# A change to a kernel

A Trainium2 kernel in raw Bass. Each change is traced through the code before it is run; then its result is given, and at the end why.

## The inputs

From the reference program:

~~~python
D_MODEL = 1024
BATCH = 1
SEQ = 512
DEPTH = 2
DEC_BATCH = 8
DEC_SEQ = 8
PAST_LEN = 2048
PAGE_SIZE = 128
N_HEADS = 16
HEAD_DIM = D_MODEL // N_HEADS
KV_HEADS = 2
GROUP = N_HEADS // KV_HEADS
IDX_HEADS = 8
IDX_DIM = 64
TOPK_MAX = 256
WINDOW = 128
N_BUCKETS = 32
MAX_DISTANCE = 128
D_FF = 2688
RMS_EPS = 1e-6
Q_BLOCK = 128
N_A_LAYERS = (DEPTH + 1) // 2
N_B_LAYERS = DEPTH // 2
QW = N_HEADS * HEAD_DIM
KVW = KV_HEADS * HEAD_DIM
A_SPLITS = (QW, QW + KVW, QW + 2 * KVW, QW + 2 * KVW + IDX_HEADS * IDX_DIM,
            QW + 2 * KVW + IDX_HEADS * IDX_DIM + IDX_DIM)
A_IN = A_SPLITS[-1] + IDX_HEADS
B_SPLITS = (QW, QW + KVW)
B_IN = QW + 2 * KVW
NEG = float(np.finfo(np.float32).min)
kernel_name = 'hybrid_dsa_swa_macaron_step'
_drawn_inputs = setup_inputs
def setup_inputs(seed: int = 0) -> dict:
    key = jax.random.key(seed)
    ks = jax.random.split(key, 18)
    n_pages = PAST_LEN // PAGE_SIZE
    n_pool = (5 * DEC_BATCH * n_pages) // 4
    def nrm(k, shape, scale=1.0):
        return jax.random.normal(k, shape, jnp.float32) * scale
    page_table = jax.random.permutation(ks[5], n_pool)[:DEC_BATCH * n_pages].reshape(DEC_BATCH, n_pages).astype(jnp.int32)
    return {
        'x_prompt': nrm(ks[0], (BATCH, SEQ, D_MODEL)),
        'x_sample': nrm(ks[1], (DEC_BATCH, DEC_SEQ, D_MODEL)),
        'cache_kv': nrm(ks[2], (N_A_LAYERS, n_pool, PAGE_SIZE, 2, KV_HEADS, HEAD_DIM)),
        'cache_idx': nrm(ks[3], (N_A_LAYERS, n_pool, PAGE_SIZE, IDX_DIM)),
        'state_win_kv': nrm(ks[4], (N_B_LAYERS, DEC_BATCH, WINDOW, 2, KV_HEADS, HEAD_DIM)),
        'page_table': page_table,
        'rel_bias': nrm(ks[6], (N_BUCKETS, N_HEADS), 0.5),
        'ffn_norm': 1.0 + nrm(ks[7], (DEPTH, 2, D_MODEL), 0.1),
        'ffn_w_gate': nrm(ks[8], (DEPTH, 2, D_MODEL, D_FF), D_MODEL ** -0.5),
        'ffn_w_up': nrm(ks[9], (DEPTH, 2, D_MODEL, D_FF), D_MODEL ** -0.5),
        'ffn_w_down': nrm(ks[10], (DEPTH, 2, D_FF, D_MODEL), D_FF ** -0.5),
        'mix_norm': 1.0 + nrm(ks[11], (DEPTH, D_MODEL), 0.1),
        'a_w_in': nrm(ks[12], (N_A_LAYERS, D_MODEL, A_IN), D_MODEL ** -0.5),
        'a_w_out': nrm(ks[13], (N_A_LAYERS, QW, D_MODEL), QW ** -0.5),
        'b_w_in': nrm(ks[14], (N_B_LAYERS, D_MODEL, B_IN), D_MODEL ** -0.5),
        'b_w_out': nrm(ks[15], (N_B_LAYERS, QW, D_MODEL), QW ** -0.5),
        'b_sinks': nrm(ks[16], (N_B_LAYERS, N_HEADS)),
        'final_norm': 1.0 + nrm(ks[17], (D_MODEL,), 0.1),
    }
def setup_inputs(seed=0):
    import zlib
    import numpy as np
    out = dict(_drawn_inputs(seed))
    spreads = {}
    factors = {'b_sinks': 5.248}
    for name, (base, spread) in spreads.items():
        noise = np.random.default_rng([zlib.crc32(name.encode()), seed]).standard_normal(out[name].shape)
        drawn = base * np.exp(spread * noise) if base else spread * noise
        out[name] = jnp.asarray(drawn.astype(out[name].dtype))
    for name, factor in factors.items():
        out[name] = (out[name] * factor).astype(out[name].dtype)
    return out
~~~

## The kernel

This version passes the check below. Parts that the changes do not touch are left out, as marked.

~~~python
import math
from contextlib import ExitStack
import concourse.bass as bass
import numpy as np
from concourse import mybir
F32 = mybir.dt.float32
F32R = mybir.dt.float32r
BF16 = mybir.dt.bfloat16
ALU = mybir.AluOpType
ACT = mybir.ActivationFunctionType
AX = mybir.AxisListType.X
P = 128
D = 1024
ND = D // P
SEQ = 512
NQT = SEQ // P
NB, NT = 8, 8
NS = NB * NT
TOK = SEQ + NS
HALF = TOK // 2
NTT = -(-TOK // P)
FF = 2688
NF = FF // P
HEADS, HD, KVH = 16, 64, 2
GRP = HEADS // KVH
IH, IDIM = 8, 64
# ... lines 27 to 38 left out
NBUCK, MAXD = 32, 128
GW = 3 * P
SKEW = HEADS * GW
# ... lines 42 to 44 left out
RING = 3
DB = NF // RING
GU_CHUNKS, DN_CHUNKS = 2 * NF, ND * RING
A_CHUNKS, B_CHUNKS = 1 + IH // 2 + 2 + GRP, 2 + GRP
def layout():
    at, chunk, acc, event = {}, 0, 0, 1
    for name, chunks, accs, events in (
# ... lines 52 to 55 left out
        chunk, acc, event = chunk + chunks, acc + accs, event + events
    return at
class Steps:
    def __init__(self, eng, sem):
        self.eng, self.sem, self.n, self.i, self.per = eng, sem, 0, None, 0
    def mark(self, ins):
        ins.then_inc(self.sem, 1)
        self.n += 1
    def settle(self):
        self.eng.wait_ge(self.sem, self.n if self.i is None else self.i * self.per + self.n)
# ... lines 66 to 69 left out
        self.i, self.per, self.first = i, per, self.n
# ... lines 71 to 161 left out
def bass_hybrid_step(nc, io):
    at = layout()
    ctx = ExitStack()
    with ctx:
        def sb(c, name, shape, dt=F32):
            return c.enter_context(nc.sbuf_tensor(name, shape, dt))
        def sem(name):
            return ctx.enter_context(nc.semaphore(name))
        X = sb(ctx, "X", [P, ND, TOK])
        XH = sb(ctx, "XH", [P, ND, TOK], F32R)
        XL = sb(ctx, "XL", [P, ND, TOK], F32R)
# ... lines 173 to 175 left out
        ssum = sb(ctx, "ssum", [P, TOK])
        sq = sb(ctx, "sq", [P, TOK])
        ident = sb(ctx, "ident", [P, P])
        identb = sb(ctx, "identb", [P, P], BF16)
        ones = sb(ctx, "ones", [P, P])
        gains = sb(ctx, "gains", [P, 7 * ND])
        warm = sb(ctx, "warm", [P, 4])
        with ExitStack() as c:
            GH = sb(c, "GH", [P, NF, TOK], F32R)
            GL = sb(c, "GL", [P, NF, TOK], F32R)
            gs = sb(c, "gs", [P, 2, TOK])
            us = sb(c, "us", [P, TOK])
        with ExitStack() as c:
            xtok = sb(c, "xtok", [P, NTT, D])
            grows = sb(c, "grows", [7 * ND, P])
            tabx = sb(c, "tabx", [NBUCK + 1, HEADS])
            coef = sb(c, "coef", [NBUCK + 1, GW])
            gvec = sb(c, "gvec", [HEADS, GW])
        mixers = {L: mixer_memory(sb, L) for L in "AB"}
        psum = ctx.enter_context(nc.psum_tensor("psum", [P, 8, SEQ], F32))
        bank = [psum[:, k, :] for k in range(8)]
# ... lines 197 to 208 stand in the diff
        gain_ps, gain_set, g_ps, g_set, g_out = (sem("gain_ps"), sem("gain_set"), sem("g_ps"), sem("g_set"),
                                                 sem("g_out"))
        identb_in, kscr_in = sem("identb_in"), sem("kscr_in")
# ... lines 212 to 217 stand in the diff
            "kict_ps", "kic_set", "dots_ps", "r_set", "r_usedS", "r_usedP", "s_evac", "kvt_ps", "kvt_sb",
            "vnew_ps", "vnew_sb", "qbd_set", "pmask_set", "maskS_set", "selb_in", "qk_ps", "nm_set", "p_set",
            "pt_ps", "pt_evac", "pv_ps", "es_in", "es_set", "o_evac", "ot_ps", "ot_evac", "kv_in", "kv_in0",
            "kv_in1", "kv_in2", "ktS_ps", "ktS_evac", "qkS_ps", "nmS_set", "psS_set", "ptS_ps", "ptS_evac",
            "ptnS_evac", "pvS_ps", "esS_in", "esS_set", "osS_set", "otS_ps", "otS_evac", "cm_used")} for L in "AB"}
        MS["A"].update({k: sem(k + "A") for k in ("lists_set", "lists_in")})
        def used(n):
            return n + 1 + RING
        def over(name):
            n = dict(ffn=GU_CHUNKS + DN_CHUNKS, inA=A_CHUNKS, inB=B_CHUNKS, out=ND)
            return used(at[name][0] + n[name if name in n else name[:3]] - 1)
        def gh_base(name):
            return NF * int(name[3]) + 1
        norm_of = {0: 0, 1: 4, 2: 1, 3: 2, 4: 5, 5: 3}
        STAT = PS[3]
        def halves(ap):
            return ap.rearrange("p (h t) -> p h t", h=2)
        def gain(n, d):
            return gains[:, n * ND + d:n * ND + d + 1]
        def acc(k):
            return PS[k % RING][:, :, 0:HALF]
        block = ctx.enter_context(nc.Block())
        @block.sync
        def _(sp):
            def chunk(n, i, per, parts):
                s = n % RING
                sp.wait_ge(w_split, n + 1 + per * i)
                for dst, src in parts(WST[s]):
                    sp.dma_start(dst, src).then_inc(stage_in[s], 16)
            def cols(w, c0, width=P):
                v = w.rearrange("(b p) n -> p b n", p=P)
                def parts(st):
                    d = st[:, 0:ND * width].rearrange("p (b c) -> p b c", b=ND)
                    return [(d[h * 64:h * 64 + 64], v[h * 64:h * 64 + 64, :, bass.ds(c0, width)]) for h in range(2)]
                return parts
            def cols_of_group(w, g):
                v = w.rearrange("(b p) n -> p b n", p=P)
                def parts(st):
                    d = st[:, :].rearrange("p (b n c) -> p b n c", b=ND, n=KVH)
                    return [(d[:, :, n], v[:, :, (n * GRP + g) * HD:(n * GRP + g + 1) * HD]) for n in range(KVH)]
                return parts
            def ffn(name, l, s):
# ... lines 260 to 269 stand in the diff
                v = wd.rearrange("(q b p) n -> q p b n", q=RING, p=P)
                with sp.Fori(0, ND) as i:
                    for q in range(RING):
                        def parts(st):
                            d = st[:, 0:DB * P].rearrange("p (b c) -> p b c", b=DB)
                            return [(d[h * 64:h * 64 + 64], v[q, h * 64:h * 64 + 64, :, bass.ds(i * P, P)])
                                    for h in range(2)]
                        chunk(n0 + GU_CHUNKS + q, i, RING, parts)
            def project_out(name, w, first, last):
                n0 = at[name][0]
# ... lines 280 to 294 left out
            def kist(b):
                ms = MS["A"]
                if b == 0:
                    sp.wait_ge(kscr_in, 16 * NB * NPG)
                if b < 2:
                    sp.wait_ge(w_used, over("ffn0"))
                else:
                    sp.wait_ge(ms["kict_ps"], 2 * (b - 1))
                sp.dma_start(mixers["A"]["kist"][:, b % 2],
                             kscr[b * NPG:(b + 1) * NPG, :].rearrange("j (k d) -> k j d", d=IDIM))\
                  .then_inc(ms[f"kist_in{b % 2}"], 16)
            def kv_pages(b):
                ms = MS["A"]
                if b == 0:
                    sp.wait_ge(ms["pmask_set"], NQT - 1)
                elif b == 1:
                    sp.wait_ge(ms["ot_evac"], 2 * NQT)
                elif b == 2:
                    sp.wait_ge(ms["maskS_set"], 1)
                else:
                    sp.wait_ge(ms["pvS_ps"], b - KV_SLOTS + 1)
                for j, page in enumerate(pages_of(b)):
# ... lines 317 to 322 stand in the diff
            o_qi = QW + 2 * KVW
            todo = [cols(w, o_qi + IH * IDIM, IDIM + IH)] + [cols(w, o_qi + c * P) for c in range(IH // 2)]
            todo += [cols(w, QW), cols(w, QW + KVW)] + [cols_of_group(w, g) for g in range(GRP)]
            for c, parts in enumerate(todo):
                chunk(n0 + c, 0, 0, parts)
# ... lines 328 to 330 left out
            project_out("outA", io["a_w_out"][0], 0, RING)
            for b in range(NB):
                kv_pages(b)
            project_out("outA", io["a_w_out"][0], RING, ND)
# ... lines 335 to 343 left out
        def _(pool):
            pool.memset(warm[:, 0:1], 0.0).then_inc(w_split, RING)
            pool.memset(warm[:, 1:2], 0.0).then_inc(w_used, RING)
            pool.memset(warm[:, 2:3], 0.0).then_inc(acc_evac, RING)
            pool.memset(warm[:, 3:4], 0.0).then_inc(gh_ready, 1)
            pool.dma_start(identb[:, :], io["c_ident"]).then_inc(identb_in, 16)
            def split(n, i, per, width):
                s = n % RING
                k = 0 if i is None else per * i
                pool.wait_ge(stage_in[s], 32 * (n // RING + 1) + (0 if i is None else 32 * (per // RING) * i))
                pool.wait_ge(w_used, n + 1 + k)
                if i is not None:
                    pool.sem_inc(carried, 1)
                nc.gpsimd.tensor_copy(WSP[s][:, 0, 0:width], WST[s][:, 0:width]).then_inc(w_hi, 1)
                pool.wait_ge(w_hi, n + 1 + k)
                nc.gpsimd.tensor_tensor(WSP[s][:, 1, 0:width], WST[s][:, 0:width],
                                        WSP[s][:, 0, 0:width].bitcast(F32), ALU.subtract).then_inc(w_split, 1)
            def ffn(name):
                n0 = at[name][0]
# ... lines 363 to 369 left out
            pool.wait_ge(w_used, over("ffn0"))
# ... lines 371 to 376 left out
            for dst, src in ((slice(0, NS), slice(NS, P)), (slice(NS, P), slice(0, NS))):
                pool.dma_start(lists[dst, 1, :], lists[src, 0, :]).then_inc(MS["A"]["lists_in"], 16)
# ... lines 379 to 384 left out
            for t in range(ND):
                split(at["outB"][0] + t, None, 0, ND * P)
            ffn("ffn3")
        @block.tensor
        def _(pe):
            mm = nc.tensor.matmul
            def mm3(out, slot, b, width, H, L, first, last):
                w = WSP[slot]
                for k, (part, x) in enumerate(((0, H), (0, L), (1, H))):
                    for h in range(2):
# ... lines 395 to 417 stand in the diff
                pe.wait_ge(acc_evac, aend - 1 + RING)
                with pe.Fori(0, ND // 2) as i:
                    for j in range(2):
                        pe.wait_ge(x_upd, 8 * e + j - 1 + 2 * i)
                        for q in range(RING):
                            n = n0 + GU_CHUNKS + j * RING + q
                            pe.wait_ge(w_split, n + 1 + RING + 2 * RING * i)
                            pe.wait_ge(gh_ready, gh_base(name) + DB * (q + 1))
                            for b in range(DB):
                                ins = mm3(acc(aend + j), n % RING, b, P, GH[:, q * DB + b, :], GL[:, q * DB + b, :],
                                          q == 0 and b == 0, q == RING - 1 and b == DB - 1)
                            ins.then_inc(w_used, 1)
            def project_out(name, aend):
                n0, _, e = at[name]
                for t in range(ND):
                    n = n0 + t
                    if t > 1:
                        pe.wait_ge(x_upd, 8 * e + t - 1)
# ... lines 436 to 441 stand in the diff
                for t in range(NTT):
                    w = min(P, TOK - t * P)
                    if t > 1:
                        pe.wait_ge(ms["kvt_sb"], t - 1)
                    bk = bank[6 + t % 2]
                    nc.tensor.transpose(bk[0:w, 0:P], m["kT"][:, t * P:t * P + w], ident[:, :])
                    nc.tensor.transpose(bk[0:w, P:2 * P], m["vT"][:, t * P:t * P + w], ident[:, :])\
                        .then_inc(ms["kvt_ps"], 1)
                for h in range(2):
                    pe.wait_ge(ms["kvt_sb"], NTT - 1 + h)
                    bk = bank[6 + (NTT + h) % 2]
# ... lines 453 to 457 left out
            def prompt_attention(L, m, ms, aend):
                units = [(i, g) for i in range(NQT) for g in range(GRP)]
                pe.wait_ge(acc_evac, aend + RING)
                pe.wait_ge(ms["kvt_sb"], NTT)
# ... lines 462 to 511 left out
            def paged_sample_attention(m, ms):
# ... lines 513 to 567 left out
                def outputs_transposed(b):
                    pe.wait_ge(ms["osS_set"], b + 1)
                    nc.tensor.transpose(bank[7][:, P:2 * P], m["os"][:, :], ident[:, :]).then_inc(ms["otS_ps"], 1)
# ... lines 571 to 625 left out
            def indexer(m, ms, a0):
# ... lines 627 to 630 left out
                pe.wait_ge(acc_evac, a0 + 3 + RING)
# ... lines 632 to 663 left out
                for i in range(1, NQT):
                    for h in range(IH):
                        pe.wait_ge(ms["r_set"], u - 1)
                        s = slice(h % 2 * IDIM, (h % 2 + 1) * IDIM)
                        mm(bank[6 + u % 2][:, 0:(i + 1) * P], m["qiT"][s, h // 2, i * P:(i + 1) * P],
                           m["kiT"][s, 0:(i + 1) * P], start=True, stop=True).then_inc(ms["dots_ps"], 1)
                        u += 1
                pe.wait_ge(ms["r_set"], u)
            pe.wait_ge(const_in, 16 * N_CONST)
            pe.wait_ge(ones_set, 1)
# ... lines 674 to 696 stand in the diff
                            if b:
                                pe.wait_ge(ms["kic_set"], 2 * b - 1 + h)
                            for k in range(4):
                                ins = nc.tensor.transpose(
                                    bank[6 + h][:, k * P:(k + 1) * P],
                                    m["kist"][:, b % 2, 8 * h + 2 * k:8 * h + 2 * k + 2, :], ident[:, :])
                            ins.then_inc(ms["kict_ps"], 1)
            pe.wait_ge(ms["kic_set"], 2 * NB)
            for t in range(NTT):
                w = min(P, TOK - t * P)
                nc.tensor.transpose(bank[6][0:w, t * 72:t * 72 + IDIM], m["kiT"][0:IDIM, t * P:t * P + w],
                                    ident[0:IDIM, 0:IDIM])
                ins = nc.tensor.transpose(bank[6][0:w, t * 72 + IDIM:(t + 1) * 72],
# ... lines 710 to 715 left out
            indexer(m, ms, a0)
            c = 1 + IH // 2
            pe.wait_ge(ms["s_evac"], 5)
            for c in range(c, c + 3):
                project(n0 + c, a0 + c, None, 0, P)
            mixer_new_rows(m, ms, a0 + c, 6)
            for c in range(c + 1, A_CHUNKS):
                project(n0 + c, a0 + c, None, 0, P)
            aend = a0 + A_CHUNKS
            prompt_attention("A", m, ms, aend)
            paged_sample_attention(m, ms)
            project_out("outA", aend)
            ffn("ffn1")
# ... lines 729 to 739 stand in the diff
            aend = a0 + B_CHUNKS
            prompt_attention("B", m, ms, aend)
            window_sample_attention(m, ms)
            project_out("outB", aend)
            ffn("ffn3")
            pe.wait_ge(x_upd, 8 * 7)
            statistics(6)
            for t in range(NTT):
                w = min(P, TOK - t * P)
                for h in range(2):
# ... lines 750 to 753 left out
                    for c in range(4):
                        ins = nc.tensor.transpose(PS[k % 3][0:w, 0, c * P:(c + 1) * P], X[:, 4 * h + c, t * P:t * P + w],
                                                  ident[:, :])
                    ins.then_inc(fin_ps, 1)
        @block.scalar
# ... lines 759 to 778 stand in the diff
            def ffn(name):
                n0, a0, e = at[name]
                root(e - 1)
                with act.Fori(0, NF // RING) as i:
                    for j in range(RING):
                        act.wait_ge(acc_evac, RING + a0 + 2 * j + 1 + 2 * RING * i)
                        fn(gs[:, j % 2, :], gs[:, j % 2, :], ACT.Silu).then_inc(silu_done, 1)
            def copy_rows(m, ms, L):
                for t in range(NTT):
                    w = min(P, TOK - t * P)
                    act.wait_ge(ms["kvt_ps"], t + 1)
                    fn(m["kvtok"][0:w, t, :], bank[6 + t % 2][0:w, 0:2 * KVW], ACT.Copy).then_inc(ms["kvt_sb"], 1)
                for h in range(2):
                    act.wait_ge(ms["vnew_ps"], h + 1)
                    fn(m["vnew"][:, 4 * h:4 * h + 4, :],
                       bank[6 + (NTT + h) % 2][0:NT, :].rearrange("t (b c) -> t b c", b=4), ACT.Copy)\
# ... lines 795 to 801 stand in the diff
                for h in range(HEADS):
                    act.dma_start(m["biasS"][h * NT:(h + 1) * NT, :],
                                  bass.AP(tensor=gscr, offset=h * GW + P - 1, ap=[[SKEW, NT], [1, NEAR]]))\
                        .then_inc(ms["strip_in"], 16)
            def prompt_attention(L, m, ms):
# ... lines 807 to 818 left out
                for u, (i, g) in enumerate(units):
# ... lines 820 to 828 left out
                    if L == "B" and g == GRP - 1:
                        act.wait_ge(ms["es_in"], i + 1)
                        fn(m["es"][:, :, :], m["es"][:, :, :], ACT.Exp).then_inc(ms["es_set"], 1)
# ... lines 832 to 855 left out
            def window_sample_attention(m, ms):
                for half in range(2):
                    act.wait_ge(ms["ktS_ps"], half + 1)
                    fn(m["KT"][:, half * HALF_B:(half + 1) * HALF_B, :].rearrange("p b k -> p (b k)"),
                       bank[3 + half][:, :], ACT.Copy).then_inc(ms["ktS_evac"], 1)
                for k, group in enumerate(LOGIT_GROUPS):
                    act.wait_ge(ms["nmS_set"], k + 1)
                    for c, b in enumerate(group):
                        fn(m["ps"][:, b, :], bank[k][:, c * NEAR:(c + 1) * NEAR], ACT.Exp,
                           bias=m["nmS"][:, b:b + 1], accum_out=m["rsS"][:, b:b + 1]).then_inc(ms["psS_set"], 1)
                act.wait_ge(ms["esS_in"], 1)
                fn(m["esS"][:, :], m["esS"][:, :], ACT.Exp).then_inc(ms["esS_set"], 1)
                for half in range(2):
# ... lines 869 to 879 stand in the diff
                act.dma_start(xtok[0:src.shape[0], t, :], src).then_inc(x_in, 16)
            act.wait_ge(gain_ps, 1)
            fn(gains[:, :], bank[6][:, 0:7 * ND], ACT.Copy).then_inc(gain_set, 1)
# ... lines 883 to 895 stand in the diff
            for name, key in (("pairm", "c_pairm"), ("cmask", "c_cmask"), ("rep", "c_rep"), ("tailm", "c_tailm")):
                dst = m[name]
                dst = dst.rearrange("p a b -> p (a b)") if name == "pairm" else dst[:, :]
                act.dma_start(dst, io[key]).then_inc(ms["mix_in"], 16)
            root(1)
            for b in range(NB):
                for h in range(2):
                    act.wait_ge(ms["kict_ps"], 2 * b + h + 1)
                    fn(m["kic"][:, b, 4 * h:4 * h + 4, :].rearrange("p a b -> p (a b)"), bank[6 + h][:, :], ACT.Copy)\
                        .then_inc(ms["kic_set"], 1)
            act.wait_ge(ms["kiw_ps"], 1)
            kw = IDIM + IH
            fn(m["kiw"][:, 0:NQT, :].rearrange("p a b -> p (a b)"), bank[6][:, 0:NQT * kw], ACT.Copy)
            fn(m["kiw"][0:NS, NQT, :], bank[6][0:NS, NQT * kw:NTT * kw], ACT.Copy).then_inc(ms["kiw_sb"], 1)
            act.wait_ge(ms["kiw_sb"], 1)
            act.dma_start(io["new_idx_prompt"][0, 0].rearrange("(t p) d -> p t d", p=P),
                          m["kiw"][:, 0:NQT, 0:IDIM]).then_inc(kiw_out, 16)
# ... lines 913 to 915 left out
            for u in range(nS + (NQT - 1) * IH):
# ... lines 917 to 921 left out
                w = (NT if u >= nS - NB // 2 else SEQ) if u < nS else ((u - nS) // IH + 2) * P
                fn(m["r"][:, u % 2, 0:w], bank[6 + u % 2][:, 0:w], ACT.Relu, scale=IDIM ** -0.5)\
                    .then_inc(ms["r_set"], 1)
            copy_rows(m, ms, "A")
            act.dma_start(io["new_kv_prompt"][0, 0].rearrange("(t p) s n d -> p t (s n d)", p=P),
                          m["kvtok"][:, 0:NQT, :]).then_inc(kv_out, 16)
            act.dma_start(io["new_kv_sample"][0].rearrange("b t s n d -> (b t) (s n d)"), m["kvtok"][0:NS, NQT, :])\
                .then_inc(kv_out, 16)
            act.wait_ge(ms["r_usedP"], (NQT - 1) * IH)
            act.wait_ge(ms["cm_used"], NQT - 1)
            act.wait_ge(kiw_out, 32)
            attention_loads(m, ms)
# ... lines 934 to 940 stand in the diff
            update(4)
            m, ms = mixers["B"], MS["B"]
            act.wait_ge(w_used, over("ffn2"))
            act.wait_ge(gh_ready, gh_base("ffn3"))
            act.dma_start(m["kv"][:, :, :], io["state_win_kv"][0].rearrange("b k s n d -> k b (s n d)"))\
                .then_inc(ms["kv_in"], 16)
            act.dma_start(io["new_win_sample"][0, :, 0:P - NT].rearrange("b k s n d -> b (k s n d)"),
                          io["state_win_kv"][0, :, NT:P].rearrange("b k s n d -> b (k s n d)")).then_inc(kv_out, 16)
            sinks, last = io["b_sinks"][0], io["rel_bias"][NBUCK - 1]
            for dst, src in ((m["wm"][:, :], io["c_wmask"]), (m["wmS"][:, :], io["c_wmaskS"])):
                act.dma_start(dst, src).then_inc(ms["mix_in"], 16)
            with nc.allow_non_contiguous_dma(reason="16 numbers, spread over the rows of the heads"):
                for row, wide, tall in ((sinks, m["nsink"], m["nsinkS"][:, :]), (last, m["es"], m["esS"][:, 0:1])):
                    act.dma_start(wide.rearrange("p n g -> p (n g)"),
                                  bass.AP(tensor=row.tensor, offset=row.offset, ap=[[0, P], [1, HEADS]]))\
                        .then_inc(ms["mix_in"], 16)
                    act.dma_start(tall, bass.AP(tensor=row.tensor, offset=row.offset,
                                                ap=[[1, HEADS], [0, NT], [1, 1]])).then_inc(ms["mix_in"], 16)
# ... lines 959 to 961 left out
            act.dma_start(io["new_win_prompt"][0, 0].rearrange("k s n d -> k (s n d)"), m["kvtok"][:, NQT - 1, :])\
                .then_inc(kv_out, 16)
            act.dma_start(io["new_win_sample"][0, :, P - NT:P].rearrange("b k s n d -> b k (s n d)"),
                          m["kvtok"][0:NS, NQT, :]).then_inc(kv_out, 16)
# ... lines 966 to 972 stand in the diff
            for t in range(NTT):
                w = min(P, TOK - t * P)
                for h in range(2):
                    k = 2 * t + h
                    act.wait_ge(fin_ps, k + 1)
                    fn(xtok[0:w, t, h * SEQ:(h + 1) * SEQ], PS[k % 3][0:w, 0, :], ACT.Copy).then_inc(fin_sb, 1)
                act.wait_ge(fin_sb, 2 * t + 2)
                dst = io["y_prompt"][0, t * P:(t + 1) * P, :] if t < NQT else \
                    io["y_sample"].rearrange("b t d -> (b t) d")
                act.dma_start(dst, xtok[0:w, t, :]).then_inc(y_out, 16)
            act.wait_ge(y_out, 16 * NTT)
        @block.vector
# ... lines 985 to 1019 stand in the diff
                dve.wait_ge(rstd_done, e + 1)
            def ffn(name):
                n0, a0, e = at[name]
                rms(e - 1)
                with dve.Fori(0, NF // RING) as i:
                    steps.loop(i, 2 * RING)
                    for j in range(RING):
                        k = 2 * RING * i
                        a, n = a0 + 2 * j, n0 + 2 * j
                        g = gs[:, j % 2, :]
                        dve.wait_ge(w_used, used(n) + k)
                        tt(halves(g), acc(a), halves(rstd[:, :]), ALU.mult).then_inc(acc_evac, 1)
                        dve.wait_ge(w_used, used(n + 1) + k)
                        dve.wait_ge(gh_ready, gh_base(name) + j + RING * i)
                        tt(halves(us[:, :]), acc(a + 1), halves(rstd[:, :]), ALU.mult).then_inc(acc_evac, 1)
# ... lines 1035 to 1039 left out
                        tt(GL[:, f, :].rearrange("p a t -> p (a t)"), us[:, :],
                           GH[:, f, :].rearrange("p a t -> p (a t)").bitcast(F32), ALU.subtract).then_inc(gh_ready, 1)
                steps.end(NF // RING)
                dve.wait_ge(gh_ready, gh_base(name) + NF)
                update(e, 0.5, a0 + GU_CHUNKS, lambda d: used(n0 + GU_CHUNKS + RING * d + RING - 1))
            def project(n, a, outs):
                dve.wait_ge(w_used, used(n))
                for k, (rows, dst, factor) in enumerate(outs):
                    src, r = acc(a)[rows], halves(rstd[rows, :])
                    if factor == 1.0:
                        ins = tt(halves(dst), src, r, ALU.mult)
                    else:
                        ins = stt(halves(dst), src, factor, r, ALU.mult, ALU.mult)
                ins.then_inc(acc_evac, 1)
            def block_diagonal(m, ms, aend):
                steps.done(nc.vector.memset(m["qbd"][:, :, :], 0.0))
                dve.wait_ge(acc_evac, aend + RING)
                for n in range(KVH):
                    h = slice(n * HD, (n + 1) * HD)
                    dst = m["qbd"][h].rearrange("p b (n g t) -> p n g b t", n=KVH, g=GRP)[:, n]
                    ins = nc.vector.tensor_copy(dst, m["qT"][h, :, SEQ:TOK].rearrange("p g (b t) -> p g b t", b=NB))
                ins.then_inc(ms["qbd_set"], 1)
            def select(scores, mask, done):
                ts(mask, scores, TAKEN / 2, MASK, ALU.is_gt, ALU.mult).then_inc(done, 1)
            def prompt_attention(L, m, ms, between, after):
                units = [(i, g) for i in range(NQT) for g in range(GRP)]
                def finish(i):
# ... lines 1067 to 1077 left out
                    for h in range(2):
                        dve.wait_ge(ms["ot_ps"], 2 * i + h + 1)
                        s = (slice(0, P), slice(4 * h, 4 * h + 4), slice(i * P, (i + 1) * P))
                        src = bank[4 + h].rearrange("p (g t) -> p g t", g=4)
                        steps.done(nc.vector.tensor_copy(XH[s], src))
                        tt(XL[s], src, XH[s].bitcast(F32), ALU.subtract).then_inc(ms["ot_evac"], 1)
                for u, (i, g) in enumerate(units):
# ... lines 1085 to 1097 left out
                    if L == "B" and g == GRP - 1:
# ... lines 1099 to 1101 left out
                        tt(m["es"][:, :, :], m["nm"][:, i], m["nsink"][:, :, :], ALU.subtract).then_inc(ms["es_in"], 1)
# ... lines 1103 to 1106 left out
            def paged_sample_attention(m, ms):
# ... lines 1108 to 1127 left out
                for b in range(NB):
# ... lines 1129 to 1147 left out
                    ts(m["os"][:, :], bank[7][:, 0:P], ri, None, ALU.mult).then_inc(ms["osS_set"], 1)
                outputs(NB - 1)
            def window_sample_attention(m, ms):
                for k, group in enumerate(LOGIT_GROUPS):
# ... lines 1152 to 1157 left out
                    tt(nm, nm, m["nsinkS"][:, :].to_broadcast([P, n]), ALU.min).then_inc(ms["nmS_set"], 1)
# ... lines 1159 to 1168 left out
                for half in range(2):
                    dve.wait_ge(ms["pvS_ps"], half + 1)
                    of = slice(half * HALF_B, (half + 1) * HALF_B)
                    tt(m["os"][:, of, :], bank[(4, 0)[half]].rearrange("p (b d) -> p b d", b=HALF_B),
                       m["riS"][:, of].unsqueeze(2).to_broadcast([P, HALF_B, P]), ALU.mult).then_inc(ms["osS_set"], 1)
                for half in range(2):
                    dve.wait_ge(ms["otS_ps"], half + 1)
                    part = []
                    for n in range(KVH):
                        h = slice(n * HD, (n + 1) * HD)
                        src = bank[1 + half][h, :].rearrange("p (b c) -> p b c", b=HALF_B)[:, :, n * HD:(n + 1) * HD]
                        t0 = SEQ + half * HALF_B * NT
                        high, low = (Z[h, 0:GRP, t0:t0 + HALF_B * NT].rearrange("p g (b t) -> p g b t", b=HALF_B)
                                     for Z in (XH, XL))
                        part.append((src.rearrange("p b (g t) -> p g b t", g=GRP), high, low))
                    for src, high, low in part:
                        steps.mark(nc.vector.tensor_copy(high, src))
                    steps.settle()
                    for src, high, low in part:
                        ins = tt(low, src, high.bitcast(F32), ALU.subtract)
                    ins.then_inc(ms["otS_evac"], 1)
# ... lines 1190 to 1196 stand in the diff
            rms(e - 1)
            lo, hi, both = slice(0, IDIM), slice(IDIM, 2 * IDIM), slice(0, P)
            wi = slice(IDIM, IDIM + IH)
            project(n0, a0, [(lo, m["kiT"][lo, :], 1.0), (lo, m["kiT"][hi, :], 1.0), (wi, sq[wi, :], 1.0)])
            for c in range(IH // 2):
                project(n0 + 1 + c, a0 + 1 + c, [(both, m["qiT"][:, c, :], 1.0)])
            dve.wait_ge(acc_evac, a0 + 1 + IH // 2 + RING)
            for src in range(2):
                for dst in range(2):
                    s, d = slice(src * 64, src * 64 + 64), slice(dst * 64, dst * 64 + 64)
                    for c in range(IH // 2):
                        ins = nc.vector.tensor_copy(m["qiS"][d, :, 2 * c + src, :],
                                                    m["qiT"][s, c, SEQ:TOK].rearrange("p (b t) -> p b t", b=NB))
# ... lines 1210 to 1222 left out
            for k in range(5):
# ... lines 1224 to 1229 left out
                else:
                    tt(scs[NS:P, SEGK:SEGW], bk[NS:P, 0:NT], m["tailm"][NS:P, :], ALU.add).then_inc(ms["s_evac"], 1)
            def sample_step(k):
                top = m["lists"][:, 0, k // 2 * 8:k // 2 * 8 + 8]
                src = m["scw"] if k > 1 else scs
# ... lines 1235 to 1272 left out
            def strips(i):
                if i == 0:
                    dve.wait_ge(ms["strip_in"], 16 * (1 + HEADS))
            def selections(u):
# ... lines 1277 to 1300 left out
                if u == sample_units[-1]:
                    dve.sem_inc(ms["lists_set"], 1)
# ... lines 1303 to 1333 left out
            def sample_mask():
                steps.done(stt(scw, rank, need, scw, ALU.is_le, ALU.mult))
                steps.done(stt(scw, scs[:, :], top, scw, ALU.is_le, ALU.subtract))
                ts(m["maskS"][:, :], scw, MASK, None, ALU.mult).then_inc(ms["maskS_set"], 1)
# ... lines 1338 to 1348 left out
            n0, a0, e = at["inB"]
# ... lines 1350 to 1356 left out
            dve.wait_ge(ms["strip_in"], 16 * (1 + HEADS))
# ... lines 1358 to 1370 left out
            for d in range(ND):
                stt(X[:, d, :], X[:, d, :], gain(6, d), rstd[:, :], ALU.mult, ALU.mult).then_inc(fin_x, 1)
# ... lines 1373 to 1376 left out
HALF_B = NB // 2
# ... lines 1378 to 1391 left out
def constants():
    p, c = np.arange(P)[:, None], np.arange(P)[None, :]
    coef = np.zeros((NBUCK + 1, GW), np.float32)
# ... lines 1395 to 1432 left out
def kernel(**inputs):
# ... lines 1434 to 1436 left out
    arrays, io = {}, {}
    given = {name: np.ascontiguousarray(a) for name, a in inputs.items()}
    given.update(constants())
    for name, a in given.items():
        arrays[f"in_{name}"] = a
        io[name] = nc.dram_tensor(f"in_{name}", a.shape, mybir.dt.from_np(a.dtype), kind="ExternalInput").ap()
    for name, shape in _OUTS:
        io[name] = nc.dram_tensor(f"out_{name}", shape, F32, kind="ExternalOutput").ap()
# ... lines 1445 to 1447 left out
~~~

## The check

Each version is built for the chip and then run in the instruction-level simulator with its race detector on. The run must end, and the outputs must be finite and agree with the reference within bounds. A version can fail by a data race, a semaphore race, a deadlock, NaN or inf, wrong values, a read of memory that it has not written, or a refusal by the build. The simulator fills memory that was never written with NaN and refuses most reads of bytes that still belong to an earlier tile. The race detector takes semaphore waits and drains, with what follows from them, as order. Queue order serves between TensorE's matmuls and transposes, except in the row-tile case below; on another engine it does not order a compute instruction's write after an earlier compute instruction's read, whatever the distance. It also counts as data races, when nothing orders them, two engines on one PSUM bank and 32-partition quadrant, reads included; two matmuls from different row tiles of one tiling mode into one bank and quadrant; and two Pool instructions in which different Q7 cores both read or both write the same 16 partitions, the cores being counted from each operand's start partition. A wait on an engine's compute instruction covers its earlier compute instructions. Most reads of SBUF or PSUM bytes last written under another tensor's name are refused, padding included.

## Change 1, to the kernel above

~~~diff
--- before.py
+++ after.py
@@ -197,12 +197,13 @@
         PS = [psum[:, 2 * k:2 * k + 2, :] for k in range(4)]
         sample_logits = psum[:, 0:5, :].rearrange("p k c -> p (k c)")
         gscr = nc.dram_tensor("gscr", [P * (SKEW + 1)], F32, kind="Internal")
+        gsrc = nc.dram_tensor("gsrc", [HEADS, GW], F32, kind="Internal").ap()
         kscr = nc.dram_tensor("kscr", [NB * NPG, PAGE * IDIM], F32, kind="Internal").ap()
         stage_in = [sem(f"stage_in{s}") for s in range(RING)]
         w_hi, w_split, w_used = sem("w_hi"), sem("w_split"), sem("w_used")
         acc_evac = sem("acc_evac")
         silu_done, gh_ready = sem("silu_done"), sem("gh_ready")
-        x_upd, sq_done, ssum_done = sem("x_upd"), sem("sq_done"), sem("ssum_done")
+        x_upd, sq_done, sq_used = sem("x_upd"), sem("sq_done"), sem("sq_used")
         xh_done, xl_done = sem("xh_done"), sem("xl_done")
         stat_done, var_done, sd_done, rstd_done = sem("stat_done"), sem("var_done"), sem("sd_done"), sem("rstd_done")
         const_in, x_in, ones_set, xt_done = sem("const_in"), sem("x_in"), sem("ones_set"), sem("xt_done")
@@ -212,6 +213,7 @@
         fin_x, fin_ps, fin_sb = sem("fin_x"), sem("fin_ps"), sem("fin_sb")
         kiw_out, kv_out, y_out = sem("kiw_out"), sem("kv_out"), sem("y_out")
         carried = sem("carried")
+        out_read = sem("out_read")
         dve_step, act_step = sem("dve_step"), sem("act_step")
         MS = {L: {k: sem(k + L) for k in (
             "mix_in", "strip_in", "kiw_ps", "kiw_sb", "rep_ps", "wbl_set", "qis_set", "kist_in0", "kist_in1",
@@ -260,10 +262,10 @@
                 n0 = at[name][0]
                 wg, wu, wd = io["ffn_w_gate"][l, s], io["ffn_w_up"][l, s], io["ffn_w_down"][l, s]
                 with sp.Fori(0, NF // RING) as i:
+                    for j in range(2 * RING):
+                        chunk(n0 + j, i, 2 * RING, cols((wg, wu)[j % 2], (i * RING + j // 2) * P))
                     if name == "ffn0":
                         gather_keys(i)
-                    for j in range(2 * RING):
-                        chunk(n0 + j, i, 2 * RING, cols((wg, wu)[j % 2], (i * RING + j // 2) * P))
                 if name == "ffn0":
                     for b in range(NF // RING, NB):
                         gather_keys(b)
@@ -317,6 +319,12 @@
                     sp.dma_start(mixers["A"][f"kv{b % KV_SLOTS}"][:, j:j + 1, :],
                                  io["cache_kv"][0, bass.ds(page, 1)].rearrange("a k s n d -> k a (s n d)"))\
                       .then_inc(ms[f"kv_in{b % KV_SLOTS}"], 16)
+            for dst, src in ((grows[0:4 * ND, :], io["ffn_norm"].rearrange(
+                    "l s (d p) -> (l s d) p", p=P)), (grows[4 * ND:6 * ND, :], io["mix_norm"].rearrange(
+                    "l (d p) -> (l d) p", p=P)), (grows[6 * ND:7 * ND, :], io["final_norm"].rearrange(
+                    "(d p) -> d p", p=P)), (tabx[0:NBUCK, :], io["rel_bias"]), (coef[:, :], io["c_coef"])):
+                sp.dma_start(dst, src).then_inc(const_in, 16)
+            sp.wait_ge(x_in, 16 * NTT)
             ffn("ffn0", 0, 0)
             w = io["a_w_in"][0]
             n0 = at["inA"][0]
@@ -395,23 +403,38 @@
                         ins = mm(out[0:width, h, :], w[:, part, b * width:(b + 1) * width],
                                  x[:, h * HALF:(h + 1) * HALF], start=first and k == 0, stop=last and k == 2)
                 return ins
+            def square_sums(d):
+                pe.wait_ge(sq_done, d + 1)
+                for h in range(2):
+                    ins = mm(STAT[:, h, 0:HALF], ones[:, :], sq[:, h * HALF:(h + 1) * HALF], start=d == 0,
+                             stop=d == ND - 1)
+                return ins
             def statistics(e):
-                pe.wait_ge(ssum_done, 8 * e + 8)
+                if e == 0:
+                    square_sums(ND - 1).then_inc(stat_done, 1)
+                    return
+                pe.wait_ge(sq_used, 8 * e + 8)
                 for h in range(2):
                     ins = mm(STAT[:, h, 0:HALF], ones[:, :], ssum[:, h * HALF:(h + 1) * HALF], start=True, stop=True)
                 ins.then_inc(stat_done, 1)
-            def project(n, a, i, per, width):
+            def project(n, a, i, per, width, fresh=None):
                 k = 0 if i is None else per * i
                 pe.wait_ge(w_split, n + 1 + RING + k)
                 pe.wait_ge(acc_evac, a + 1 + k)
+                if fresh is not None:
+                    pe.wait_ge(x_upd, 8 * fresh - 1)
                 for b in range(ND):
+                    if fresh is not None:
+                        pe.wait_ge(xl_done, 8 * (fresh - 1) + b + 1)
                     ins = mm3(acc(a), n % RING, b, width, XH[:, b, :], XL[:, b, :], b == 0, b == ND - 1)
                 ins.then_inc(w_used, 1)
             def ffn(name):
                 n0, a0, e = at[name]
-                pe.wait_ge(xl_done, 8 * e)
-                statistics(e - 1)
-                with pe.Fori(0, NF // RING) as i:
+                for j in range(2 * RING):
+                    project(n0 + j, a0 + j, None, 0, P, e if j == 0 else None)
+                    if j == 0:
+                        statistics(e - 1)
+                with pe.Fori(1, NF // RING) as i:
                     for j in range(2 * RING):
                         project(n0 + j, a0 + j, i, 2 * RING, P)
                 aend = a0 + GU_CHUNKS
@@ -436,6 +459,8 @@
                     pe.wait_ge(w_split, n + 1 + RING)
                     for b in range(ND):
                         ins = mm3(acc(aend + t % 2), n % RING, b, P, XH[:, b, :], XL[:, b, :], b == 0, b == ND - 1)
+                        if t == ND - 1 and b < ND - 1:
+                            ins.then_inc(out_read, 1)
                     ins.then_inc(w_used, 1)
             def mixer_new_rows(m, ms, a, first_bank):
                 pe.wait_ge(acc_evac, a + RING)
@@ -674,23 +699,29 @@
             nc.tensor.transpose(bank[6][:, 0:7 * ND], grows[:, :], ident[0:7 * ND, 0:7 * ND]).then_inc(gain_ps, 1)
             mm(bank[7][0:HEADS, 0:GW], tabx[:, :], coef[:, :], start=True, stop=True).then_inc(g_ps, 1)
             pe.wait_ge(x_in, 16 * NTT)
+            pe.wait_ge(gain_set, 1)
+            pe.wait_ge(g_set, 1)
             for d in range(ND):
                 if d > 2:
                     pe.wait_ge(x_upd, d - 2)
+                if d > 1:
+                    square_sums(d - 2).then_inc(sq_used, 1)
                 for t in range(NTT):
                     w = min(P, TOK - t * P)
                     ins = nc.tensor.transpose(PS[d % RING][:, t // 4, t % 4 * P:t % 4 * P + w],
                                               xtok[0:w, t, d * P:(d + 1) * P], ident[0:w, 0:w])
                 ins.then_inc(xt_done, 1)
+            square_sums(ND - 2).then_inc(sq_used, 1)
             ffn("ffn0")
             m, ms = mixers["A"], MS["A"]
             n0, a0, e = at["inA"]
-            pe.wait_ge(xl_done, 8 * e)
-            statistics(e - 1)
-            pe.wait_ge(rstd_done, e)
             for c in range(1 + IH // 2):
-                project(n0 + c, a0 + c, None, 0, IDIM + IH if c == 0 else P)
-                if c:
+                project(n0 + c, a0 + c, None, 0, IDIM + IH if c == 0 else P, None if c else e)
+                if c == 0:
+                    statistics(e - 1)
+                else:
+                    if c == 1:
+                        pe.wait_ge(rstd_done, e)
                     for b in (2 * c - 2, 2 * c - 1):
                         pe.wait_ge(ms[f"kist_in{b % 2}"], 16 * (b // 2 + 1))
                         for h in range(2):
@@ -729,11 +760,11 @@
             ffn("ffn2")
             m, ms = mixers["B"], MS["B"]
             n0, a0, e = at["inB"]
-            pe.wait_ge(xl_done, 8 * e)
-            statistics(e - 1)
+            for c in range(3):
+                project(n0 + c, a0 + c, None, 0, P, None if c else e)
+                if c == 0:
+                    statistics(e - 1)
             pe.wait_ge(rstd_done, e)
-            for c in range(3):
-                project(n0 + c, a0 + c, None, 0, P)
             mixer_new_rows(m, ms, a0 + c, 6)
             for c in range(c + 1, B_CHUNKS):
                 project(n0 + c, a0 + c, None, 0, P)
@@ -759,20 +790,24 @@
         def _(act):
             fn = nc.scalar.activation
             steps = Steps(act, act_step)
-            def update(e, deferred=False):
+            def update(e, layer=None):
                 def high(d):
                     fn(XH[:, d, :], X[:, d, :], ACT.Copy, scale=gain(norm_of[e], d)).then_inc(xh_done, 1)
+                def square(d):
+                    if e or d:
+                        act.wait_ge(sq_used, 8 * e + d)
+                    fn(sq[:, :], X[:, d, :], ACT.Square).then_inc(sq_done, 1)
                 for d in range(ND):
+                    if layer is not None and d == ND - 1:
+                        for c in range(ND - 1):
+                            act.wait_ge(out_read, (ND - 1) * layer + c + 1)
+                            high(c)
                     act.wait_ge(x_upd, 8 * e + d + 1)
-                    if e or d:
-                        act.wait_ge(ssum_done, 8 * e + d)
-                    fn(sq[:, :], X[:, d, :], ACT.Square).then_inc(sq_done, 1)
-                    if e in norm_of and not deferred:
+                    if layer is not None and d == ND - 1:
+                        act.wait_ge(w_used, over({2: "outA", 5: "outB"}[e]))
+                    if e in norm_of and (layer is None or d == ND - 1):
                         high(d)
-                if deferred:
-                    act.wait_ge(w_used, over({2: "outA", 5: "outB"}[e]))
-                    for d in range(ND):
-                        high(d)
+                    square(d)
             def root(e):
                 act.wait_ge(var_done, e + 1)
                 fn(rstd[:, :], rstd[:, :], ACT.Sqrt).then_inc(sd_done, 1)
@@ -795,7 +830,7 @@
                         .then_inc(ms["vnew_sb"], 1)
                 act.wait_ge(ms["kvt_sb"], NTT)
             def attention_loads(m, ms):
-                act.wait_ge(g_out, 16)
+                act.wait_ge(g_out, 32)
                 act.dma_start(m["strip"].rearrange("p n g x -> p (n g) x"),
                               bass.AP(tensor=gscr, offset=P - 1, ap=[[SKEW, P], [GW, HEADS], [1, 2 * P]]))\
                     .then_inc(ms["strip_in"], 16)
@@ -869,11 +904,7 @@
                     act.wait_ge(ms["ptS_ps"], half + 1)
                     fn(m["ptsn"][:, half * HALF_B:(half + 1) * HALF_B, :].rearrange("p b k -> p (b k)"),
                        bank[(7, 3)[half]][0:NT, :], ACT.Copy).then_inc(ms["ptnS_evac"], 1)
-            for dst, src in ((ident[:, :], io["c_ident"]), (grows[0:4 * ND, :], io["ffn_norm"].rearrange(
-                    "l s (d p) -> (l s d) p", p=P)), (grows[4 * ND:6 * ND, :], io["mix_norm"].rearrange(
-                    "l (d p) -> (l d) p", p=P)), (grows[6 * ND:7 * ND, :], io["final_norm"].rearrange(
-                    "(d p) -> d p", p=P)), (tabx[0:NBUCK, :], io["rel_bias"]), (coef[:, :], io["c_coef"])):
-                act.dma_start(dst, src).then_inc(const_in, 16)
+            act.dma_start(ident[:, :], io["c_ident"]).then_inc(const_in, 16)
             for t in range(NTT):
                 src = io["x_prompt"][0, t * P:(t + 1) * P, :] if t < NQT else \
                     io["x_sample"].rearrange("b t d -> (b t) d")
@@ -883,13 +914,14 @@
             act.wait_ge(g_ps, 1)
             fn(gvec[:, :], bank[7][0:HEADS, 0:GW], ACT.Copy).then_inc(g_set, 1)
             act.wait_ge(g_set, 1)
-            act.dma_start(bass.AP(tensor=gscr, offset=0, ap=[[GW, HEADS], [SKEW + 1, P], [1, GW]]),
-                          gvec[:, :].unsqueeze(1).to_broadcast([HEADS, P, GW])).then_inc(g_out, 16)
+            act.dma_start(gsrc[:, :], gvec[:, :]).then_inc(g_out, 16)
             act.wait_ge(gain_set, 1)
             update(0)
             act.wait_ge(g_out, 16)
             ffn("ffn0")
             update(1)
+            act.dma_start(bass.AP(tensor=gscr, offset=0, ap=[[GW, HEADS], [SKEW + 1, P], [1, GW]]),
+                          gsrc.unsqueeze(1).to_broadcast([HEADS, P, GW])).then_inc(g_out, 16)
             m, ms = mixers["A"], MS["A"]
             act.wait_ge(w_used, over("ffn0"))
             act.wait_ge(gh_ready, gh_base("ffn1"))
@@ -934,7 +966,7 @@
             prompt_attention("A", m, ms)
             paged_sample_attention(m, ms)
             act.wait_ge(kv_out, 32)
-            update(2, deferred=True)
+            update(2, layer=0)
             ffn("ffn1")
             update(3)
             ffn("ffn2")
@@ -966,7 +998,7 @@
             prompt_attention("B", m, ms)
             window_sample_attention(m, ms)
             act.wait_ge(kv_out, 16 * 5)
-            update(5, deferred=True)
+            update(5, layer=1)
             ffn("ffn3")
             update(6)
             root(6)
@@ -985,35 +1017,42 @@
         def _(dve):
             tt, stt, ts = nc.vector.tensor_tensor, nc.vector.scalar_tensor_tensor, nc.vector.tensor_scalar
             steps = Steps(dve, dve_step)
-            def update(e, scale=1.0, aend=0, used_at=None, deferred=False):
-                def low(d):
-                    dve.wait_ge(xh_done, 8 * e + d + 1)
-                    stt(XL[:, d, :], X[:, d, :], gain(norm_of[e], d), XH[:, d, :].bitcast(F32), ALU.mult, ALU.subtract)\
-                        .then_inc(xl_done, 1)
-                def rest(d):
+            def low(e, d):
+                dve.wait_ge(xh_done, 8 * e + d + 1)
+                stt(XL[:, d, :], X[:, d, :], gain(norm_of[e], d), XH[:, d, :].bitcast(F32), ALU.mult, ALU.subtract)\
+                    .then_inc(xl_done, 1)
+            def load_x():
+                for d in range(ND):
+                    dve.wait_ge(xt_done, d + 1)
+                    nc.vector.tensor_copy(X[:, d, 0:SEQ], PS[d % RING][:, 0, :])
+                    nc.vector.tensor_copy(X[:, d, SEQ:TOK], PS[d % RING][:, 1, 0:NS]).then_inc(x_upd, 1)
+                    if d:
+                        low(0, d - 1)
+                low(0, ND - 1)
+            def update(e, scale, aend, used_at, deferred=False):
+                def add_squares(d):
                     dve.wait_ge(sq_done, 8 * e + d + 1)
                     if d == 0:
-                        nc.vector.tensor_copy(ssum[:, :], sq[:, :]).then_inc(ssum_done, 1)
+                        nc.vector.tensor_copy(ssum[:, :], sq[:, :]).then_inc(sq_used, 1)
                     else:
-                        dve.wait_ge(ssum_done, 8 * e + d)
-                        tt(ssum[:, :], ssum[:, :], sq[:, :], ALU.add).then_inc(ssum_done, 1)
-                    if e in norm_of and not deferred:
-                        low(d)
+                        dve.wait_ge(sq_used, 8 * e + d)
+                        tt(ssum[:, :], ssum[:, :], sq[:, :], ALU.add).then_inc(sq_used, 1)
                 for d in range(ND):
-                    if e == 0:
-                        dve.wait_ge(xt_done, d + 1)
-                        nc.vector.tensor_copy(X[:, d, 0:SEQ], PS[d % RING][:, 0, :])
-                        nc.vector.tensor_copy(X[:, d, SEQ:TOK], PS[d % RING][:, 1, 0:NS]).then_inc(x_upd, 1)
-                    else:
-                        dve.wait_ge(w_used, used_at(d))
-                        stt(halves(X[:, d, :]), acc(aend + d % 2), scale, halves(X[:, d, :]), ALU.mult, ALU.add)\
-                            .then_inc(x_upd, 1)
-                    rest(d)
-                if deferred:
-                    for d in range(ND):
-                        low(d)
+                    if deferred and d == ND - 1:
+                        for c in range(ND - 2):
+                            low(e, c)
+                    dve.wait_ge(w_used, used_at(d))
+                    stt(halves(X[:, d, :]), acc(aend + d % 2), scale, halves(X[:, d, :]), ALU.mult, ALU.add)\
+                        .then_inc(x_upd, 1)
+                    if e in norm_of and deferred and d == ND - 1:
+                        low(e, d - 1)
+                    if e in norm_of and (not deferred or d == ND - 1):
+                        low(e, d)
+                    add_squares(d)
             def rms(e):
                 dve.wait_ge(stat_done, e + 1)
+                if e == 0:
+                    dve.sem_inc(sq_used, 1)
                 ts(halves(rstd[:, :]), STAT[:, :, 0:HALF], 1.0 / D, EPS, ALU.mult, ALU.add).then_inc(var_done, 1)
                 dve.wait_ge(sd_done, e + 1)
                 nc.vector.reciprocal(rstd[:, :], rstd[:, :]).then_inc(rstd_done, 1)
@@ -1190,7 +1229,7 @@
             nc.vector.memset(tabx[NBUCK:NBUCK + 1, :], MASK)
             nc.vector.memset(ones[:, :], 1.0).then_inc(ones_set, 1)
             dve.wait_ge(gain_set, 1)
-            update(0)
+            load_x()
             ffn("ffn0")
             m, ms = mixers["A"], MS["A"]
             n0, a0, e = at["inA"]
~~~

### Trace

**Step 1. The diff, in order.**
- Setup: new DRAM `gsrc` [16, 384]. `ssum_done` becomes `sq_used`. New semaphore `out_read`.
- SP: weight chunks go before `gather_keys(i)`. Five constant loads arrive from ACT, then `sp.wait_ge(x_in, 16 * NTT)`.
- PE: `square_sums` accumulates event 0 in STAT (banks 6, 7). `project` gains `fresh`. The first trip of `ffn` is peeled. `out_read` is raised in `project_out`. The start loop and the heads of inA and inB are reordered.
- ACT: `update` has a new order and a `layer`. `gscr` is filled from `gsrc` after `update(1)`, and the strip wait becomes `g_out` 32.
- DVE: `load_x` replaces `update(0)`. The `low` calls move, and `rms(0)` adds one to `sq_used`.

**Step 2. Constants.** Is the count of `const_in` kept? ACT issues ident, and SP issues three pieces of grows, then tabx and coef: six in all, as before. PE waits for the whole `16 * N_CONST`, so the order between queues is irrelevant. The DVE memset of tabx row 32 is disjoint from rows 0:32. ACT issues the x loads with no wait on SP, so SP's `x_in` wait of 80 is met.

**Step 3. gsrc.** The first DMA writes it and raises `g_out` to 16. ACT passes `act.wait_ge(g_out, 16)` before `ffn("ffn0")`, so the later read of `gsrc` is ordered after it and gvec may be overwritten. The source pattern is [384,16],[0,128],[1,384], and only the source repeats. The destination names each element once: the p step is 6145 and the 16 heads span 6144. It ends at 127·6145+6144, inside 128·6145. There are 2048 runs, far below the descriptor limit of the Trainium skill's DMA page. Both strip loads wait for 32.

**Step 4. Start loop: deadlock?** PE runs d=0 and d=1 and raises `xt_done` to 2. DVE copies X block 0 (`x_upd` 1), ACT runs high(0) and square(0), and `sq_done` is 1. PE at d=2 does square_sums(0), making `sq_used` 1, then the transposes. At d=3 it waits for `x_upd` 1 and `sq_done` 2. ACT's square(1) needs `x_upd` 2 and `sq_used` 1, both already reachable. At d=7, square_sums(5) makes `sq_used` 6, and after the loop square_sums(6) makes it 7. ACT's square(7) waits for 7. The chain runs through. DVE's low(0, d-1) waits for `xh_done` d, and high(d-1) needs only `x_upd` d, raised before it.

**Step 5. Banks at the start.** Banks 6 and 7 hold the gain transpose and g before STAT. The added waits `gain_set` and `g_set` cover both ACT reads. The transposes use `PS[d % RING]`, banks 0 to 5, so each STAT bank has one accumulation group open: start at d=0, stop at d=7. This satisfies the zero-region rule of the PSUM page. `ones_set` is waited for earlier.

**Step 6. The eighth `sq_used`.** PE gives seven increments; square_sums(7) goes to `stat_done`. DVE waits for `stat_done` 1, then `dve.sem_inc(sq_used, 1)` makes 8. ACT's square(0) of event 1 waits for 8, so it overwrites sq only after PE's last read. Can other increments meet that wait? All seven from PE precede `stat_done`, and DVE's next is behind `sq_done` 9. Only one order exists. Event 1 then runs from 9 to 16, and `statistics(1)` waits for 16. ssum is first written there, and statistics(0) does not read it.

**Step 7. `fresh`.** ffn0 has e=1: project 0 waits for `x_upd` 7, then `xl_done` b+1. PS[0] was last filled at d=6 and read by the copy that raises `x_upd` to 7. PS[1] was last filled at d=7; is project 1 guarded? Project 0 at b=7 waits for `xl_done` 8, behind `x_upd` 8 on DVE. `xl_done` follows DVE's wait for `xh_done`, so XH is covered too. Later, with inA e=2, the wait is `x_upd` 15 = 8+7: update d=6 read `acc(aend)`, and GU_CHUNKS is 42 with no evacuation counted for the down products, so inA starts on that same buffer. The other buffer is closed by the last `xl_done` again. For ffn1, 23 = 16+7.

**Step 8. Peeled trip.** Chunks n0..n0+5 run with k=0, and the Fori from 1 adds 6i: trip 1 adds 6, trip 6 adds 36, the last chunk being n0+41. Slot and bank choices survive because 6 is divisible by 3. PE needs an evacuation first at j=3; by then project 0 and the statistics are issued, so DVE can finish rms and evacuate.

**Step 9. inA and inB heads.** Statistics follow project 0. The kist transposes into banks 6 and 7 come in c=1 behind `rstd_done` 2, after DVE read STAT. inB holds `mixer_new_rows` behind `rstd_done` 5. Projects 1 and 2 use the ring buffers only. Statistics wait for `sq_used`, which needs ACT's squares, so earlier ACT reads of banks 6 and 7 are behind it.

**Step 10. Out projection.** XH and XL are operands of all eight column blocks. Is block c overwritten too early? At t=7 the last matmul of block c raises `out_read` for c=0..6, and block 7 raises `w_used`. ACT's high(c) waits for `7*layer + c + 1`: 1..7, then 8..14. mm3 has read both XH and XL of c by then, and matmuls complete in order. DVE's low(c) waits for `xh_done` 8e+c+1, so XL is behind the same point. Block 7 waits for `w_used`.

**Step 11. Deadlock there?** ACT's square(6) needs `sq_used` 8e+6, given by add_squares(5). DVE at d=7 runs low 0..5, fed by high 0..5; PE at t=7 needs `x_upd` 8e+6, already given. DVE then updates X block 7, `x_upd` reaches 8e+8, ACT runs high(7) and square(7), and DVE runs low(6), low(7) and add_squares(7). Each `xh_done` index matches: 8e+7, 8e+8. No cycle.

**Step 12. Overwrites of X and gs.** X of event 1 overwrites what ACT's square read in event 0; DVE no longer waits for `sq_done` directly. The path is `sq_done` to PE to `stat_done` to rms(0). The reads in low go through `xl_done`, PE and `w_used`. The first GH write in ffn0 follows `sd_done`, behind ACT's `g_out` wait, so aliased gvec is free.

**Step 13. Left out.** The bodies of `gather_keys` and the DVE calls of `update` for outA and outB are unseen; printed `update` now lacks defaults. The verdict takes it that they fit.

**Step 14. Weighing.** No fault was found. The riskiest new access is ACT's early write of XH blocks 0..6 while the out projection still runs. It is closed by `act.wait_ge(out_read, (ND - 1) * layer + c + 1)`. Next comes the sq handover, closed by `dve.sem_inc(sq_used, 1)` behind `stat_done`. The version is expected to pass.

Verdict before the run: it passes the check (chance of passing: 87 in 100).

### Result

The version passed the check. It also gave the right result on a Trainium2 chip.

## Why change 1 passed

A near version failed with a semaphore race:

~~~text
SemaphoreRace: SP (I-59) waits for semaphore $119 x_in >= 48, which can be met by Activation (I-12001) (incremented it to 16), Activation (I-12002) (incremented it to 32), Activation (I-12003) (incremented it to 48) and also by Activation (I-12003) (incremented it to 48), Activation (I-12004) (incremented it to 64), Activation (I-12005) (incremented it to 80): on hardware the wait may pass after either.
~~~

From that version to this one:

~~~diff
--- before.py
+++ after.py
@@ -325,5 +325,5 @@
                     "(d p) -> d p", p=P)), (tabx[0:NBUCK, :], io["rel_bias"]), (coef[:, :], io["c_coef"])):
                 sp.dma_start(dst, src).then_inc(const_in, 16)
-            sp.wait_ge(x_in, 16 * (NTT - 2))
+            sp.wait_ge(x_in, 16 * NTT)
             ffn("ffn0", 0, 0)
             w = io["a_w_in"][0]
~~~

The easiest place to break is SP's new wait on `x_in`. ACT issues five x loads, each with `.then_inc(x_in, 16)` on one semaphore and with no wait between them. `NTT` is 5 for 576 tokens, so `sp.wait_ge(x_in, 16 * NTT)` asks for 80, the sum of every increment that `x_in` ever gets. Only the completion of all five loads can meet it.

The near version asked for `16 * (NTT - 2)`, which is 48. Its message names SP's wait `x_in >= 48` and two ways to meet it: I-12001 to I-12003, or I-12003 to I-12005. The deciding rule is in the message and the check: different increments must not be able to meet one wait. The Trainium skill's DMA page gives the chip's side: a load finishes on up to 16 engines independently, completion is not FIFO per issuing engine, and loads in flight that share a semaphore can fill each other's count.

In the printed code SP's next work is weight chunks, guarded by `w_split`, and none of it reads `xtok`. PE, which does read it, keeps its own `pe.wait_ge(x_in, 16 * NTT)`. So the near wait was ambiguous, but no wrong value is shown to follow from it; its outcome on a chip was not run.

The trace in hindsight. The forecast was right. Steps 4 to 12 decided it; their semaphore counts hold on recount. Step 4's "needs only `x_upd` d" is too narrow: in ACT's queue high(d-1) also stands behind square(d-2), which waits for `sq_used` d-2. PE raises that before `xt_done` reaches d, so the chain still runs. Step 2 tested the new `x_in` wait only for being met. It never asked which loads could meet it, the point the near version broke; the 80 it wrote down is all five loads, which closes that risk.

Step 13 is false in "printed `update` now lacks defaults": `scale`, `aend` and `used_at` lost theirs, but `deferred=False` stays. The same step left the unseen bodies of `gather_keys` and the DVE `update` calls for outA and outB open; the pass settles that they fit. It also settles, for the checker and the tried chip run, the early XH writes and the `sq_used` handover.

To carry over. When a change adds a wait on a semaphore that several DMAs in flight raise with nothing ordering them, check that the threshold counts all of their increments that are not ordered after the wait, since a partial total does not say which transfers have landed.
